# A change to a kernel

A Trainium2 kernel in raw Bass. Each change is traced through the code before it is run; then its result is given, and at the end why.

## The inputs

From the reference program:

~~~python
D_MODEL = 1024
BATCH = 1
SEQ = 512
DEPTH = 2
DEC_BATCH = 1
DEC_SEQ = 32
PAST_LEN = 256
CHUNK = 64
A_PAST_CHUNKS = 8
N_HEADS_A = 8
HEAD_DIM_A = 64
REL_MIN = -(CHUNK - 1)
REL_MAX = 2 * CHUNK
N_REL = REL_MAX - REL_MIN + 1
N_HEADS_B = 4
HEAD_K_B = 64
HEAD_V_B = 128
GATE_RANK = 16
GATE_NORM = 16.0
CONV_W = 31
D_FF = 4 * D_MODEL
N_AB_LAYERS = (DEPTH + 1) // 2
N_C_LAYERS = DEPTH // 2
EPS = 1e-6
WA = N_HEADS_A * HEAD_DIM_A
KB = N_HEADS_B * HEAD_K_B
VB = N_HEADS_B * HEAD_V_B
P_AB = 3 * WA + 2 * KB + 2 * VB + GATE_RANK
kernel_name = "chunk_band_gla_conformer_hybrid_step"
_drawn_inputs = setup_inputs
def setup_inputs(seed: int = 0) -> dict:
    key = jax.random.key(seed)
    ks = jax.random.split(key, 32)
    def nrm(k, shape, scale):
        return jax.random.normal(k, shape, jnp.float32) * scale
    la_len = min(A_PAST_CHUNKS * CHUNK, PAST_LEN)
    return {
        "x_prompt": nrm(ks[0], (BATCH, SEQ, D_MODEL), 1.0),
        "x_sample": nrm(ks[1], (DEC_BATCH, DEC_SEQ, D_MODEL), 1.0),
        "cache_a_k": nrm(ks[2], (N_AB_LAYERS, DEC_BATCH, la_len, N_HEADS_A, HEAD_DIM_A), 1.0),
        "cache_a_v": nrm(ks[3], (N_AB_LAYERS, DEC_BATCH, la_len, N_HEADS_A, HEAD_DIM_A), 1.0),
        "state_b": nrm(ks[4], (N_AB_LAYERS, DEC_BATCH, N_HEADS_B, HEAD_K_B, HEAD_V_B), 0.5),
        "cache_c": nrm(ks[5], (N_C_LAYERS, DEC_BATCH, CONV_W - 1, D_MODEL), 0.5),
        "norm_mix_g": 1.0 + nrm(ks[6], (DEPTH, D_MODEL), 0.02),
        "norm_ffn_g": 1.0 + nrm(ks[7], (DEPTH, D_MODEL), 0.02),
        "w_in_ab": nrm(ks[8], (N_AB_LAYERS, D_MODEL, P_AB), D_MODEL ** -0.5),
        "a_q_norm_g": 1.0 + nrm(ks[9], (N_AB_LAYERS, HEAD_DIM_A), 0.02),
        "a_k_norm_g": 1.0 + nrm(ks[10], (N_AB_LAYERS, HEAD_DIM_A), 0.02),
        "a_rel_bias": nrm(ks[11], (N_AB_LAYERS, N_HEADS_A, N_REL), 0.5),
        "b_gate_w_up": nrm(ks[12], (N_AB_LAYERS, GATE_RANK, KB), GATE_RANK ** -0.5),
        "b_gate_b": nrm(ks[13], (N_AB_LAYERS, KB), 0.1),
        "b_out_norm_g": 1.0 + nrm(ks[14], (N_AB_LAYERS, HEAD_V_B), 0.02),
        "w_out_ab": nrm(ks[15], (N_AB_LAYERS, D_MODEL, D_MODEL), D_MODEL ** -0.5),
        "c_w_pw1": nrm(ks[16], (N_C_LAYERS, D_MODEL, 2 * D_MODEL), D_MODEL ** -0.5),
        "c_b_pw1": nrm(ks[17], (N_C_LAYERS, 2 * D_MODEL), 0.02),
        "c_w_dw": nrm(ks[18], (N_C_LAYERS, CONV_W, D_MODEL), CONV_W ** -0.5),
        "c_b_dw": nrm(ks[19], (N_C_LAYERS, D_MODEL), 0.02),
        "c_ln_g": 1.0 + nrm(ks[20], (N_C_LAYERS, D_MODEL), 0.02),
        "c_ln_b": nrm(ks[21], (N_C_LAYERS, D_MODEL), 0.02),
        "c_w_pw2": nrm(ks[22], (N_C_LAYERS, D_MODEL, D_MODEL), D_MODEL ** -0.5),
        "c_b_pw2": nrm(ks[23], (N_C_LAYERS, D_MODEL), 0.02),
        "w_ffn_up": nrm(ks[24], (DEPTH, D_MODEL, D_FF), D_MODEL ** -0.5),
        "w_ffn_down": nrm(ks[25], (DEPTH, D_FF, D_MODEL), D_FF ** -0.5),
    }
def setup_inputs(seed=0):
    import zlib
    import numpy as np
    out = dict(_drawn_inputs(seed))
    spreads = {}
    factors = {'a_q_norm_g': 111.813,
     'b_out_norm_g': 16.531,
     'c_b_dw': 3.75,
     'c_ln_g': 141.157,
     'c_ln_b': 126.556,
     'c_b_pw2': 96.759,
     'norm_ffn_g': 5.043,
     'a_rel_bias': 4.889}
    for name, (base, spread) in spreads.items():
        noise = np.random.default_rng([zlib.crc32(name.encode()), seed]).standard_normal(out[name].shape)
        drawn = base * np.exp(spread * noise) if base else spread * noise
        out[name] = __import__('jax').numpy.asarray(drawn.astype(out[name].dtype))
    for name, factor in factors.items():
        out[name] = (out[name] * factor).astype(out[name].dtype)
    return out
~~~

## The kernel

This version passes the check below. Parts that the changes do not touch are left out, as marked.

~~~python
from contextlib import ExitStack
import concourse.bass as bass
from concourse import mybir
F32 = mybir.dt.float32
F32R = mybir.dt.float32r
ACT = mybir.ActivationFunctionType
ALU = mybir.AluOpType
AX = mybir.AxisListType
P = 128
D = 1024
KT = D // P
SEQ, DEC = 512, 32
TOK = SEQ + DEC
HALF = TOK // 2
TT = SEQ // P
NF = 4 * D // D
CHUNK = 64
HA, DA = 8, 64
HB, DKB, DVB = 4, 64, 128
PAST = 256
NREL = 192
RANK = 16
# ... lines 23 to 29 stand in the diff
U_IN, U_OUT, U_FFN0 = 0, 12, 16
U_PW1 = U_FFN0 + 8 * NF
U_PW2 = U_PW1 + 8
U_FFN1 = U_PW2 + 4
U_END = U_FFN1 + 8 * NF
FFN_ORDER = [("up", 0)] + [s for c in range(1, NF) for s in (("up", c), ("down", c - 1))] + [("down", NF - 1)]
# ... lines 36 to 41 left out
def tile0(u):
    return 8 + 2 * u + (2 if u >= U_PW2 else 0)
def levels():
    return [64 >> n for n in range(7)]
def hybrid_kernel(nc, x_prompt, x_sample, cache_a_k, cache_a_v, state_b, cache_c, norm_mix_g, norm_ffn_g,
# ... lines 47 to 50 left out
    ctx = ExitStack()
    def sb(stack, name, shape, dt=F32):
        return stack.enter_context(nc.sbuf_tensor(name, shape, dt))
    def sem(name):
        return ctx.enter_context(nc.semaphore(name))
    resid = sb(ctx, "resid", [P, KT, TOK])
    with ExitStack() as over:
        w_raw = sb(over, "w_raw", [P, 2, KT, 256])
    lev0 = sb(ctx, "lev0", [P, 2 * KT * 256])[:, 0:7 * TOK].rearrange("p (l t) -> p l t", l=7)
    with ExitStack() as over:
# ... lines 61 to 64 left out
    lev1 = sb(ctx, "lev1", [P, 2, 2 * KT * 256])[:, 0, 0:7 * TOK].rearrange("p (l t) -> p l t", l=7)
    ident = sb(ctx, "ident", [P, P])
    ones = sb(ctx, "ones", [P, P])
    mean_d = sb(ctx, "mean_d", [P, P])
    mean_ha = sb(ctx, "mean_ha", [P, P])
    masks = sb(ctx, "masks", [P, 8, P])
    vec_rows = sb(ctx, "vec_rows", [V_N, P])
    vecs = sb(ctx, "vecs", [P, V_N])
# ... lines 73 to 80 stand in the diff
    state_s = sb(ctx, "state_s", [P, 2, DVB])
    sq = sb(ctx, "sq", [P, 2, CW])
    sumsq = sb(ctx, "sumsq", [P, TOK])
    rstd = sb(ctx, "rstd", [P, CW])
    xn = sb(ctx, "xn", [P, 3, TOK])
    small = sb(ctx, "small", [P, 16])
    no_use = sb(ctx, "no_use", [P, 1])
    with ExitStack() as over:
# ... lines 89 to 97 left out
    with ExitStack() as over:
        vb_rows = sb(over, "vb_rows", [P, TT + 1, HB * DVB])
        kd_rows = sb(over, "kd_rows", [P, TT + 1, HB * DKB])
    with ExitStack() as over:
        sb(over, "under_x", [P, 2, KT, TOK])
# ... lines 103 to 108 stand in the diff
            lr = sb(mix, "lr", [RANK, TOK])
            with ExitStack() as part:
                qk_sq = sb(part, "qk_sq", [P, 8, TOK])
                wlr = sb(part, "wlr", [P, KT, RANK])
                wlr_h = sb(part, "wlr_h", [P, KT, P], F32R)
                wlr_l = sb(part, "wlr_l", [P, KT, P], F32R)
            with ExitStack() as part:
                bias = sb(part, "bias", [P, 4, 512])
                cv_rows = sb(part, "cv_rows", [P, 2, HA * DA])
                probs = sb(part, "probs", [P, 6, 512])
                mean_row = sb(part, "mean_row", [P, 2 * P])
                pick_row = sb(part, "pick_row", [P, HB, P])
            with ExitStack() as part:
                sb(part, "under_pair", [P, 3072])
                pair = sb(part, "pair", [P, 2, 2, P])
        with ExitStack() as mix:
# ... lines 125 to 135 stand in the diff
    r_tok = xn[:, 0, :]
    lev = (lev0, lev1)
    kd, qe = sq[:, :, 0:TOK], xn[:, 1:3, :]
    prob, prob_T = probs[:, 0:4, :], probs[:, 4:6, :]
    ck_rows, k_rows = bias[:, 2:4, :], probs[:, 0:TT + 1, :]
# ... lines 141 to 150 left out
    ps = ctx.enter_context(nc.psum_tensor("ps", [P, 8, 512], F32))
# ... lines 152 to 158 left out
    def sum_ps(n, w=HALF):
        return ps[:, 4 + 2 * n:6 + 2 * n, 0:w]
# ... lines 161 to 166 left out
    x_landed = [sem(f"x_landed{c}") for c in range(TT + 1)]
    gains_landed, rows_landed = sem("gains_landed"), sem("rows_landed")
    late_landed = sem("late_landed")
    w_landed = [sem("w_landed0"), sem("w_landed1")]
    w_hi, w_lo = sem("w_hi"), sem("w_lo")
    consts = sem("consts")
    gains_T, gains_ready = sem("gains_T"), sem("gains_ready")
    r_ready = sem("r_ready")
    vec_T = sem("vec_T")
    vec_ready = sem("vec_ready")
    gemm_done = sem("gemm_done")
    slot_free = [sem("slot_free0"), sem("slot_free1")]
    sq_ready, sumsq_step, ms_ready, std_ready, rstd_ready = (sem(n) for n in (
        "sq_ready", "sumsq_step", "ms_ready", "std_ready", "rstd_ready"))
    xn_ready, xh_ready, xl_ready = sem("xn_ready"), sem("xh_ready"), sem("xl_ready")
    relu2_done, hidh_done, hidl_done = sem("relu2_done"), sem("hidh_done"), sem("hidl_done")
    wlr_hi, wlr_lo = sem("wlr_hi"), sem("wlr_lo")
    qk_sq_ready, qk_ms, qk_std, qk_norm = (sem(n) for n in ("qk_sq_ready", "qk_ms", "qk_std", "qk_norm"))
    resid_saved, resid_back = sem("resid_saved"), sem("resid_back")
    lev_ready = [sem("lev_ready0"), sem("lev_ready1")]
    rel_built, rel_stored, bias_landed, bias_ready = (sem(n) for n in (
        "rel_built", "rel_stored", "bias_landed", "bias_ready"))
    lr_done, lr_ready, gate_done, gate_abs, gate_min, gate_ln, bt_ready, eb_ready = (sem(n) for n in (
        "lr_done", "lr_ready", "gate_done", "gate_abs", "gate_min", "gate_ln", "bt_ready", "eb_ready"))
    rows_T = sem("rows_T")
    rows_out = [sem("rows_out_a"), sem("rows_out_v")]
    inverse_ready = sem("inverse_ready")
    silu_done, rows_made = sem("silu_done"), sem("rows_made")
    pair_zero, masks_ready, corners_ready = (sem(n) for n in ("pair_zero", "masks_ready", "corners_ready"))
    score_done, score_read, nmax_ready, exp_done, prob_ready, probT_done, probT_ready, o_done, o_copied = (
        sem(n) for n in ("score_done", "score_read", "nmax_ready", "exp_done", "prob_ready", "probT_done",
                         "probT_ready", "o_done", "o_copied"))
    lev_diff, lev_exp, kd_diff, kd_exp, kd_ready, kd_T, kd_rows_ready = (sem(n) for n in (
        "lev_diff", "lev_exp", "kd_diff", "kd_exp", "kd_ready", "kd_T", "kd_rows_ready"))
    pairs_done, picked, kv_done, state_ready, ob_done, ob_ready = (sem(n) for n in (
# ... lines 202 to 213 stand in the diff
    stored = sem("stored")
    def sum_flat(n):
        return ps[:, 4 + 2 * n:6 + 2 * n, :].rearrange("p a b -> p (a b)")
    TURNS = 5 * HA // 2
    def head(n):
# ... lines 219 to 244 left out
    CH = CW // 2
    def cv_half(c):
        return slice(c * CH, (c + 1) * CH)
# ... lines 248 to 253 left out
    def cv_sq_of(j):
        return sq[:, j // 2 % 2, cv_half(j % 2)]
# ... lines 256 to 260 left out
    def _(sp):
        xp = x_prompt[0].rearrange("(c p) d -> c p d", p=P)
        for c in range(TT):
            sp.dma_start(x_rows[:, c, :], xp[c]).then_inc(x_landed[c], 16)
        sp.dma_start(x_rows[0:DEC, TT, :], x_sample[0]).then_inc(x_landed[TT], 16)
        def load_parameters():
            for at, n, src in ((V_B1, 16, as_rows(c_b_pw1)), (V_BDW, 8, as_rows(c_b_dw)), (V_LNG, 8, as_rows(c_ln_g)),
                               (V_LNB, 8, as_rows(c_ln_b)), (V_B2, 8, as_rows(c_b_pw2)), (V_GB, 2, as_rows(b_gate_b)),
                               (V_ON, 1, b_out_norm_g)):
                sp.dma_start(vec_rows[at:at + n, :], src).then_inc(rows_landed, 16)
            for at, src in ((V_QG, a_q_norm_g), (V_KG, a_k_norm_g)):
                for b in range(2):
# ... lines 273 to 278 stand in the diff
            sp.dma_start(state_s[:], state_b[0, 0].rearrange("(a b) k v -> (b k) a v", b=2)).then_inc(rows_landed, 16)
        def stream(u0, units, source, first=False):
            if first:
                for s in range(2):
                    sp.dma_start(w_raw[:, s], source(s)).then_inc(w_landed[s], 16)
                    if s == 0:
                        load_parameters()
            with sp.Fori(1 if first else 0, units // 2) as i:
                for s in range(2):
                    sp.wait_ge(w_lo, i * 2 + (u0 + s - 1))
                    sp.dma_start(w_raw[:, s], source(i * 2 + s)).then_inc(w_landed[s], 16)
        def columns(w, at=0):
            v = w_view(w)
            return lambda n: v[:, :, bass.ds(n * 256 + at, 256)]
        def ffn(layer, u0):
            for n, (way, c) in enumerate(FFN_ORDER):
                src = (columns(w_ffn_up[layer], c * D) if way == "up"
                       else columns(w_ffn_down[layer][c * D:(c + 1) * D, :]))
                stream(u0 + 4 * n, 4, src)
        stream(U_IN, 12, columns(w_in_ab[0]), first=True)
        sp.wait_ge(pairs_done, 10)
# ... lines 300 to 305 left out
        for k in range(KT):
            sp.wait_ge(y_stage, 2 * (k + 1))
            sp.dma_start(yp[:, :, k * P:(k + 1) * P], y_rows[:, k % 2, 0:TT, :]).then_inc(y_stored[k % 2], 16)
            sp.dma_start(y_sample[0][:, k * P:(k + 1) * P], y_rows[0:DEC, k % 2, TT, :])\
                .then_inc(y_stored[k % 2], 16)
        for n in range(2):
            sp.wait_ge(y_stored[n], 32 * (KT // 2))
    @block.gpsimd
    def _(pool):
# ... lines 315 to 331 left out
        def sum_squares(n, k, parity, first):
# ... lines 333 to 335 left out
            else:
                pool.wait_ge(sumsq_step, k + 8 * n)
                pool.tensor_tensor(sumsq[:], sumsq[:], sq[:, parity, 0:TOK], ALU.add).then_inc(sumsq_step, 1)
# ... lines 339 to 381 left out
        def store_rows(rows, prompt, sample):
            pool.dma_start(prompt[0, 0].rearrange("(c p) h d -> p c (h d)", p=P), rows[:, 0:TT, :])\
                .then_inc(stored, 16)
            pool.dma_start(sample[0, 0].rearrange("t h d -> t (h d)"), rows[0:DEC, TT, :]).then_inc(stored, 16)
# ... lines 386 to 401 left out
        pool.dma_start(sb_prompt[0, 0].rearrange("(a b) k v -> (b k) a v", b=2), state[:]).then_inc(stored, 16)
        pool.dma_start(sb_sample[0, 0].rearrange("(a b) k v -> (b k) a v", b=2), state_s[:]).then_inc(stored, 16)
        sum_all(1)
        sum_all(2)
        pool.wait_ge(gemm_done, tile0(U_PW1))
# ... lines 407 to 412 stand in the diff
        pool.dma_start(cc_sample[0, 0], ccn[:, 1, :]).then_inc(stored, 16)
        sum_all(3)
        pool.wait_ge(stored, 16 * 8)
    @block.scalar
    def _(act):
# ... lines 418 to 422 left out
        for at, src in ((V_MIX, norm_mix_g), (V_FFN, norm_ffn_g)):
            act.dma_start(vec_rows[at:at + 16, :], as_rows(src)).then_inc(gains_landed, 16)
        def split_hi(u, i, d):
            s = d % 2
            act.wait_ge(w_landed[s], i * 16 + 16 * (u // 2 + d // 2 + 1))
            if not (u == 0 and isinstance(i, int) and i == 0 and d < 2):
                act.wait_ge(gemm_done, i * 2 * 2 + (tile0(u + d - 2) + 2))
            act.activation(w_h[s][:], w_raw[:, s], ACT.Copy).then_inc(w_hi, 1)
# ... lines 431 to 441 left out
        def square(n, k, parity, ready, at):
            act.wait_ge(ready, at)
# ... lines 444 to 446 left out
        def resid_tile(k):
            return resid[:, k, :] if isinstance(k, int) else \
                resid[:, bass.ds(k, 1), :].rearrange("p o t -> p (o t)")
        def hi_gain(x0, xh, k, gain, ready, at):
            act.wait_ge(ready, at)
            act.activation(xh[:, k, :] if isinstance(k, int) else
                           xh[:, bass.ds(k, 1), :].rearrange("p o t -> p (o t)"), resid_tile(k), ACT.Copy,
                           scale=vecs[:, bass.ds(k + gain, 1)]).then_inc(xh_ready, 1)
        def frame_std(n):
            act.wait_ge(ms_ready, n + 1)
            act.activation(halves(sumsq[:]), sum_ps(0), ACT.Sqrt, bias=eps[:, 0:1]).then_inc(std_ready, 1)
        act.wait_ge(consts, 1)
        act.wait_ge(gains_ready, 1)
        for k in range(KT):
            hi_gain(0, x_h, k, V_MIX, slot_free[k % 2], k // 2 + 1)
            if k == 3:
# ... lines 463 to 469 stand in the diff
            for k in range(KT):
                act.wait_ge(xn_ready, k + 1)
                act.activation(x_h[:, k, :], xn[:, k % 3, :], ACT.Copy).then_inc(xh_ready, 1)
        def square_qk(u, m):
            act.wait_ge(slot_free[m], tile0(u) // 2 + 1)
            act.activation(qk_sq[:, 2 * u + m, :], proj[:, 2 * u + m, :], ACT.Square).then_inc(qk_sq_ready, 1)
        def std_qk(t):
            act.wait_ge(qk_ms, t + 1)
            act.wait_ge(qk_norm, t + 2)
            act.activation(halves(sumsq[:]), sum_ps(t % 2), ACT.Sqrt, bias=eps[:, 0:1]).then_inc(qk_std, 1)
        def copy_rows(g):
# ... lines 481 to 484 left out
            act.activation(dst, src, ACT.Copy).then_inc(rows_out[0], 1)
        def gate_logs():
            for n in range(2):
                act.wait_ge(gate_done, n + 1)
                own(act.activation(halves(gl_a[:, n, :]), sum_ps(n), ACT.Abs, bias=vecs[:, V_GB + n:V_GB + n + 1]))
                act.activation(gl_a[:, n, :], gl_a[:, n, :], ACT.Exp, scale=-1.0).then_inc(gate_abs, 1)
# ... lines 491 to 530 left out
        def exp_level(g, group):
# ... lines 532 to 534 left out
            act.activation(z, z, ACT.Exp, scale=1.0 / 16).then_inc(lev_exp, 1)
        for t in range(TURNS + 3):
# ... lines 537 to 545 left out
            if t == 6:
                act.wait_ge(bt_ready, 10)
                act.activation(eb, bt, ACT.Exp, scale=1.0 / 16).then_inc(eb_ready, 1)
            if t == 7:
                for g in range(2):
                    act.wait_ge(kd_diff, g + 1)
                    act.activation(kd[:, g, :], kd[:, g, :], ACT.Exp, scale=1.0 / 16).then_inc(kd_exp, 1)
# ... lines 553 to 603 left out
        for k in range(KT):
# ... lines 605 to 617 left out
            act.activation(x_h[:, k, :], src, ACT.Copy).then_inc(xh_ready, 1)
        def squares_of(n, u0, gain=None):
            def evacuate(i, s):
                for m in range(2):
                    k, at = i * 4 + (2 * s + m), i * 2 + (tile0(u0 + s) // 2 + 1)
# ... lines 623 to 627 left out
        def hidden(layer, c, u0):
            base = 4 * 8 * layer + 8 * c
            def evacuate(i, s):
                for m in range(2):
                    act.wait_ge(slot_free[m], i * 2 + (tile0(u0 + s) // 2 + 1))
                    act.activation(relu2[:, m, :], relu[:, m, :], ACT.Square).then_inc(relu2_done, 1)
                    act.wait_ge(relu2_done, i * 4 + (base + 2 * s + m + 1))
                    act.activation(hid_h[c % 2][:, bass.ds(i * 4 + (2 * s + m), 1), :].rearrange("p o t -> p (o t)"),
                                   relu2[:, m, :], ACT.Copy).then_inc(hidh_done, 1)
            return evacuate
        def ffn(layer, u0, last):
            for n, (way, c) in enumerate(FFN_ORDER):
# ... lines 640 to 645 left out
                    last(u)
        ffn(0, U_FFN0, lambda u: phase(u, 4, squares_of(2, u)))
        norm(2, X_MIX1)
        def gate(i, s):
            m = i * 2 + s
# ... lines 651 to 670 stand in the diff
                gate(i, s)
                split_hi(U_PW1, i, s + 2)
                diagonals(i, s)
# ... lines 674 to 683 stand in the diff
        act.activation(ccn[:, 1, :], flat(1)[0:PAD, :], ACT.Copy).then_inc(slot_free[1], 1)
        act.activation(no_use[:], eps[:], ACT.Sqrt)
        def cv_deviation(c):
            act.wait_ge(cv_var, KT * (c + 1))
            act.activation(rstd[:, cv_half(c)], sum_ps(1, CH)[:, c, :], ACT.Sqrt, bias=eps[:, 0:1]).then_inc(cv_std, 1)
        for j in range(2 * KT):
# ... lines 690 to 693 left out
            act.activation(cv_sq_of(j), cv[:, k, cv_half(c)], ACT.Square).then_inc(cv_sq, 1)
# ... lines 695 to 697 left out
        for j in range(2 * KT):
            c, k = j // KT, j % KT
            act.wait_ge(cv_norm, j + 1)
            if j >= 3 and c == 0:
                act.wait_ge(cv_lo, j - 2)
# ... lines 703 to 706 left out
            act.activation(x_h[:, k, cv_span(c)], xn[:, j % 3, cv_span(c)], ACT.Copy).then_inc(cv_hi, 1)
        act.wait_ge(stored, 16 * 8)
        phase(U_PW2, 4, squares_of(3, U_PW2, V_FFN + 8))
        def y_out(u):
            for i in range(2):
                for s in range(2):
                    if u + 2 * i + s + 1 < U_END:
                        split_hi(u, i, s + 1)
                    for m in range(2):
# ... lines 716 to 720 left out
                        act.activation(y_rows[:, k % 2, 0:TT, :], b[:, 0:SEQ].rearrange("p (c f) -> p c f", f=P),
                                       ACT.Copy).then_inc(y_stage, 1)
                        act.activation(y_rows[0:DEC, k % 2, TT, :], b[0:DEC, 512:512 + P], ACT.Copy)\
# ... lines 724 to 726 left out
    def _(pe):
        pe.wait_ge(gains_landed, 32)
        pe.wait_ge(consts, 1)
        pe.transpose(ps[:, 4, 0:V_B1], vec_rows[0:V_B1, :], ident[0:V_B1, 0:V_B1]).then_inc(gains_T, 1)
        for k in range(KT):
            if k >= 2:
                pe.wait_ge(slot_free[k % 2], k // 2)
            for c in range(TT + 1):
                if k == 0:
                    pe.wait_ge(x_landed[c], 16)
                M = width(c)
# ... lines 738 to 747 stand in the diff
        ins.then_inc(vec_T, 1)
        def keep_clock(n, bank):
            any_bits = ones[:].bitcast(mybir.dt.bfloat16)
            for _ in range(n):
                pe.matmul(ps[:, bank, 0:2 * P], any_bits[:, 0:P], any_bits, start=True, stop=True)
        def mean_of(dst, src, w, n=HALF, start=True, stop=True):
            for a in range(2):
                ins = pe.matmul(dst[:, a, :], w[:], src[:, a * n:(a + 1) * n], start=start, stop=stop)
            return ins
        def norm(n):
            pe.wait_ge(sumsq_step, 8 * (n + 1))
            mean_of(sum_ps(0), sumsq, mean_d).then_inc(ms_ready, 1)
        def tile(s, m, xh, xl, ready=None):
            for k in range(KT):
                if ready:
                    ready(k)
                w = slice(m * P, (m + 1) * P)
                for q, (a, b) in enumerate(((w_h, xh), (w_h, xl), (w_l, xh))):
# ... lines 766 to 769 left out
        def unit(u0, i, s, xh, xl, ready=None, between=None):
            pe.wait_ge(w_lo, i * 2 + (u0 + s + 1))
            for m in range(2):
                pe.wait_ge(slot_free[m], i * 2 + tile0(u0 + s) // 2)
# ... lines 774 to 776 left out
        def together(u0, s, xh, xl, ready):
            pe.wait_ge(w_lo, u0 + s + 1)
            for m in range(2):
                pe.wait_ge(slot_free[m], tile0(u0 + s) // 2)
# ... lines 781 to 790 left out
        def by_halves(u0, s, xh, xl, ready):
            pe.wait_ge(w_lo, u0 + s + 1)
            for m in range(2):
                pe.wait_ge(slot_free[m], tile0(u0 + s) // 2)
# ... lines 795 to 818 left out
        def qk_mean(t):
            pe.wait_ge(qk_sq_ready, t + 1)
            pe.wait_ge(qk_norm, t + 1)
            mean_of(sum_ps(t % 2), qk_sq[:, t, :], mean_ha).then_inc(qk_ms, 1)
# ... lines 823 to 847 left out
        def gates():
# ... lines 849 to 853 left out
            for n in range(2):
                mean_of(sum_ps(n), lr, gate_w[:, n * P:(n + 1) * P]).then_inc(gate_done, 1)
# ... lines 856 to 863 left out
        pe.wait_ge(slot_free[1], tile0(6) // 2)
# ... lines 865 to 871 left out
        def project_step(j):
# ... lines 873 to 875 left out
            if k == 0:
                pe.wait_ge(slot_free[m], tile0(u) // 2)
# ... lines 878 to 884 left out
        def scores(t):
# ... lines 886 to 889 left out
            for k, at, nk in parts:
                for e in range(2):
                    n, rows = 2 * t + e, slice(e * DA, (e + 1) * DA)
# ... lines 893 to 911 left out
        def values(t):
# ... lines 913 to 918 left out
            for j, w in tiles:
                rows = v_rows[0:w, j, :] if c < TT else (cv_rows[:, j, :] if j < 2 else v_rows[0:w, TT, :])
# ... lines 921 to 928 left out
        for t in range(TURNS + 2):
            steps = list(range(64 * t // TURNS, 64 * (t + 1) // TURNS)) if t < TURNS else []
            if t >= 2:
                turn(2 * t - 4)
                if t == TURNS:
                    pe.wait_ge(slot_free[0], tile0(U_OUT) // 2)
# ... lines 935 to 945 left out
            elif t > TURNS:
                pe.wait_ge(slot_free[1], tile0(U_OUT) // 2)
# ... lines 948 to 955 left out
        def pairs(d):
# ... lines 957 to 960 left out
            for half in range(2):
# ... lines 962 to 966 left out
                for n in range(4 * half + (0 if c < TT or half else 2), 4 * half + 4):
                    for b in range(2):
                        rows = slice(b * DKB, (b + 1) * DKB)
# ... lines 970 to 1035 left out
        def concat(k):
            if k == 3:
                pe.wait_ge(ob_rstd, 1)
                for h in range(HB):
                    if h >= 2:
                        pe.wait_ge(ob_cat, h - 1)
                    mean_of(sum_ps(1 - h % 2), rstd, pick_row[:, h, :]).then_inc(ob_spread, 1)
# ... lines 1043 to 1048 left out
        def ffn(layer, u0, x0, last):
            for n, (way, c) in enumerate(FFN_ORDER):
                u = u0 + 4 * n
                if way == "up":
# ... lines 1053 to 1056 left out
                    continue
# ... lines 1058 to 1063 left out
        keep_clock(28, 6)
        norm(2)
        keep_clock(60, 6)
        def gated(i, d):
            s = d % 2
            pe.wait_ge(w_lo, i * 2 + (U_PW1 + d + 1))
            for m in range(2):
                pe.wait_ge(slot_free[m], i * 2 + tile0(U_PW1 + d) // 2)
                first = isinstance(i, int) and i + d + m == 0
                tile(s, m, x_h, x_l, (lambda k: pe.wait_ge(xl_ready, X_MIX1 + k + 1)) if first else None)
# ... lines 1074 to 1106 stand in the diff
            at = SEQ if n == 0 else SEQ + PAD + DEC
# ... lines 1108 to 1128 stand in the diff
            for s in range(2):
                unit(U_PW2, i, s, x_h, x_l)
        def last_down(u, h, l):
            def rows_of(k):
                pe.wait_ge(y_ready, k + 1)
                if k >= 2:
                    pe.wait_ge(y_stage, 2 * (k - 1))
                for c in range(TT + 1):
                    ins = pe.transpose(sum_flat(k % 2)[0:width(c), c * P:(c + 1) * P], y_fin[:, k % 2, frames(c)],
                                       ident[:])
                ins.then_inc(y_T, 1)
            for i in range(2):
                for s in range(2):
                    pe.wait_ge(w_lo, u + 2 * i + s + 1)
                    for m in range(2):
                        k = 4 * i + 2 * s + m
                        pe.wait_ge(slot_free[m], tile0(u + 2 * i + s) // 2)
# ... lines 1146 to 1151 left out
    def _(dve):
# ... lines 1153 to 1159 left out
        dve.engine_nop().then_inc(conv_ready, 1)
        dve.engine_nop().then_inc(taps_done, 2)
# ... lines 1162 to 1164 left out
        def split_lo(u, i, d):
            s = d % 2
            dve.wait_ge(w_hi, i * 2 + (u + d + 1))
            dve.tensor_tensor(w_l[s][:], w_raw[:, s], w_h[s][:].bitcast(F32), ALU.subtract).then_inc(w_lo, 1)
# ... lines 1169 to 1179 left out
        def lo_gain(k, x0, xl, xh, gain):
            dve.wait_ge(xh_ready, k + (x0 + 1))
            r, l, h = at(resid, k), at(xl, k), at(xh, k).bitcast(F32)
            dve.scalar_tensor_tensor(out=l, in0=r, scalar=vecs[:, bass.ds(k + gain, 1)], in1=h,
                                     op0=ALU.mult, op1=ALU.subtract).then_inc(xl_ready, 1)
# ... lines 1185 to 1188 left out
        def lo(k, x0, src):
            dve.wait_ge(xh_ready, x0 + k + 1)
            dve.tensor_tensor(x_l[:, k, :], src, x_h[:, k, :].bitcast(F32), ALU.subtract).then_inc(xl_ready, 1)
        def norm(n, x0, gain):
            dve.wait_ge(std_ready, n + 1)
            own(dve.reciprocal(rstd[:, 0:TOK], sumsq[:]))
            for k in range(KT + 1):
                if k < KT:
                    if k >= 3:
                        dve.wait_ge(xl_ready, x0 + k - 2)
                    dve.scalar_tensor_tensor(out=xn[:, k % 3, :], in0=resid[:, k, :],
                                             scalar=vecs[:, gain + k:gain + k + 1], in1=rstd[:, 0:TOK],
                                             op0=ALU.mult, op1=ALU.mult).then_inc(xn_ready, 1)
                if k >= 1:
                    lo(k - 1, x0, xn[:, (k - 1) % 3, :])
        def at(tensor, t):
            return tensor[:, t, :] if isinstance(t, int) else tensor[:, bass.ds(t, 1), :].rearrange("p o t -> p (o t)")
        for k in range(KT + 1):
            if k < KT:
                dve.wait_ge(gemm_done, k + 1)
                dve.tensor_copy(resid[:, k, :], flat(k % 2)[:, 0:TOK]).then_inc(slot_free[k % 2], 1)
            if k == 5:
                split_lo(0, 0, 0)
            if k:
                dve.wait_ge(slot_free[(k - 1) % 2], (k + 1) // 2)
                lo_gain(k - 1, X_MIX0, x_l, x_h, V_MIX)
        dve.wait_ge(vec_T, 1)
        own(dve.tensor_copy(vecs[:, V_B1:V_N], ps[:, 7, V_B1:V_N]))
        for k in range(4):
            dve.tensor_scalar(g_qk[:, k:k + 1], vecs[:, V_QG:V_QG + 1], DA ** -0.5, None, ALU.mult)
# ... lines 1219 to 1233 stand in the diff
        def scaled(u, m):
            dve.wait_ge(gemm_done, tile0(u) + m + 1)
            out = proj[:, 2 * u + m, :]
            if u < 2:
                out = out[:, ::-1]
            if u == 6:
                dve.scalar_tensor_tensor(out=halves(out), in0=slot(m), scalar=DKB ** -0.5, in1=halves(r_tok),
                                         op0=ALU.mult, op1=ALU.mult).then_inc(slot_free[m], 1)
                return
            dve.tensor_tensor(halves(out), slot(m), halves(r_tok), ALU.mult).then_inc(slot_free[m], 1)
        def norm_qk(t):
# ... lines 1245 to 1247 left out
            dve.scalar_tensor_tensor(out=proj[:, t, :], in0=proj[:, t, :], scalar=g_qk[:, t:t + 1],
                                     in1=rstd[:, 0:TOK], op0=ALU.mult, op1=ALU.mult).then_inc(qk_norm, 1)
# ... lines 1250 to 1281 left out
        def biased(n):
# ... lines 1283 to 1291 left out
            dve.tensor_tensor_reduce(prob[0:M, b, 0:nk], ps[0:M, 4 + n % 2, 0:nk], bias[0:M, h % 4, first:first + nk],
                                     1.0, -3.0e38, ALU.add, ALU.max, small[0:M, b:b + 1]).then_inc(score_read, 1)
# ... lines 1294 to 1312 left out
        def cumulated(g):
# ... lines 1314 to 1316 left out
            for c in range(TT + 1):
                dve.tensor_tensor_scan(bt[:, g, frames(c)], ones[:, 0:width(c)], gl_b[:, g, frames(c)], 0.0,
                                       ALU.mult, ALU.add).then_inc(bt_ready, 1)
# ... lines 1320 to 1326 left out
        def decayed(g):
# ... lines 1328 to 1330 left out
            dve.tensor_tensor(qe[:, g, :], proj[:, T_QB + g, :], eb[:, g, :], ALU.mult).then_inc(kd_ready, 1)
# ... lines 1332 to 1348 left out
        for t in range(TURNS + 2):
# ... lines 1350 to 1378 left out
            if 16 <= t < 19:
                if t == 16:
                    dve.wait_ge(gemm_done, tile0(11))
# ... lines 1382 to 1410 left out
        def new_state(m):
# ... lines 1412 to 1418 left out
            else:
                last = frames(c).stop - 1
                dve.scalar_tensor_tensor(out=st, in0=st, scalar=eb[b:b + DKB, h // 2, last:last + 1], in1=kv,
                                         op0=ALU.mult, op1=ALU.add).then_inc(state_ready, 1)
        def gated_ob(h):
# ... lines 1424 to 1426 left out
            dve.scalar_tensor_tensor(out=o, in0=o, scalar=vecs[:, V_ON:V_ON + 1], in1=proj[:, T_GB + h, :],
                                     op0=ALU.mult, op1=ALU.mult).then_inc(ob_gated, 1)
# ... lines 1429 to 1446 left out
        for h in range(HB + 1):
            if h < HB:
                dve.wait_ge(ob_spread, h + 1)
                o = halves(proj[:, T_VB + h, :])
                dve.tensor_tensor(o, sum_ps(1 - h % 2), o, ALU.mult).then_inc(ob_cat, 1)
# ... lines 1452 to 1454 left out
        def add_resid(u0, bias_at=None, x0=None, gain=None):
            def evacuate(i, s):
                for m in range(2):
                    k = i * 4 + (2 * s + m)
                    dve.wait_ge(gemm_done, i * 4 + (tile0(u0 + s) + m + 1))
                    r = halves(at(resid, k))
                    if bias_at is None:
                        dve.tensor_tensor(r, slot(m), r, ALU.add).then_inc(slot_free[m], 1)
                    else:
                        dve.scalar_tensor_tensor(out=r, in0=slot(m), scalar=vecs[:, bass.ds(k + bias_at, 1)], in1=r,
                                                 op0=ALU.add, op1=ALU.add).then_inc(slot_free[m], 1)
# ... lines 1466 to 1469 left out
        def hidden(layer, c, u0):
            base = 32 * layer + 8 * c
            def evacuate(i, s):
                for m in range(2):
                    t = i * 4 + (2 * s + m)
                    dve.wait_ge(gemm_done, i * 4 + (tile0(u0 + s) + m + 1))
                    dve.wait_ge(hidl_done, t + base + 1)
                    dve.scalar_tensor_tensor(out=halves(relu[:, m, :]), in0=slot(m), scalar=0.0, in1=halves(r_tok),
                                             op0=ALU.max, op1=ALU.mult).then_inc(slot_free[m], 1)
                    dve.wait_ge(hidh_done, t + (base + 1))
                    dve.tensor_tensor(at(hid_l[c % 2], t), relu2[:, m, :], at(hid_h[c % 2], t).bitcast(F32),
                                      ALU.subtract).then_inc(hidl_done, 1)
# ... lines 1482 to 1494 left out
        dve.wait_ge(glu_edges, 3)
        def glu_conv(i, s):
            m = i * 2 + s
            dve.wait_ge(slot_free[0], m + (tile0(U_PW1) // 2 + 1))
            dve.wait_ge(gemm_done, i * 4 + (tile0(U_PW1 + s) + 2))
            u = at(glu, m)
            for to, ps_part, frames_ in ((PAD, ps[:, 2, 0:HALF], slice(0, HALF)),
                                         (PAD + HALF, ps[:, 3, 0:SEQ - HALF], slice(HALF, SEQ)),
                                         (2 * PAD + SEQ, ps[:, 3, SEQ - HALF:HALF], slice(SEQ, TOK))):
                n = frames_.stop - frames_.start
                ins = dve.scalar_tensor_tensor(out=u[:, to:to + n], in0=ps_part,
                                               scalar=vecs[:, bass.ds(m + V_B1, 1)], in1=sig[:, s, frames_],
                                               op0=ALU.add, op1=ALU.mult)
            ins.then_inc(slot_free[1], 1)
            dve.wait_ge(slot_free[1], m + (tile0(U_PW1) // 2 + 1))
            y, odd = at(cv, m), rstd[:]
            w = w_dw[:].rearrange("p k c -> p (k c)")
            taps = range(PE_TAPS, CONV)
            for n, t in enumerate(taps):
                if n == 8 and not (isinstance(m, int) and m == KT - 1):
                    split_lo(U_PW1, i, s + 2)
                to = (y, odd)[n % 2]
                tap = w[:, bass.ds(m * CONV + t, 1)]
                src = u[:, t:t + CW]
                if n == 0:
                    ins = dve.tensor_scalar(y, src, tap, vecs[:, bass.ds(m + V_BDW, 1)], ALU.mult, ALU.add)
# ... lines 1521 to 1540 stand in the diff
            for s in range(2):
                glu_conv(i, s)
        glu_conv(KT // 2 - 1, 0)
        glu_conv(KT // 2 - 1, 1)
        for c in range(2):
# ... lines 1546 to 1552 stand in the diff
            own(dve.reciprocal(rstd[:, cv_half(c)], rstd[:, cv_half(c)]))
        def cv_scaled(j):
            c, k = j // KT, j % KT
            for to, of in cv_frames(c):
                y = cv[:, k, of]
                ins = dve.tensor_tensor(y if c == 0 else xn[:, j % 3, to], y, rstd[:, of], ALU.mult)
# ... lines 1559 to 1563 left out
        for j in range(2 * KT):
            dve.wait_ge(cv_hi, j + 1)
            l, src, h = (a[:, n, cv_span(j // KT)] for a, n in ((x_l, j % KT), (xn, j % 3), (x_h, j % KT)))
            dve.tensor_tensor(l, src, h.bitcast(F32), ALU.subtract).then_inc(cv_lo, 1)
            if j + 2 < 2 * KT:
                if j + 2 >= KT:
                    dve.wait_ge(cv_lo, j)
# ... lines 1571 to 1573 left out
        def y_out(u):
            for i in range(2):
                for s in range(2):
                    if u + 2 * i + s + 1 < U_END:
                        split_lo(u, i, s + 1)
                    for m in range(2):
                        k = 4 * i + 2 * s + m
                        dve.wait_ge(gemm_done, tile0(u + 2 * i + s) + m + 1)
# ... lines 1582 to 1586 left out
                        dve.engine_nop().then_inc(slot_free[m], 1)
# ... lines 1588 to 1616 left out
~~~

## The check

Each version is built for the chip and then run in the instruction-level simulator with its race detector on. The run must end, and the outputs must be finite and agree with the reference within bounds. A version can fail by a data race, a semaphore race, a deadlock, NaN or inf, wrong values, a read of memory that it has not written, or a refusal by the build. The simulator fills memory that was never written with NaN and refuses most reads of bytes that still belong to an earlier tile.

## Change 1, to the kernel above

~~~diff
--- before.py
+++ after.py
@@ -23,7 +23,8 @@
 CONV = 31
 PAD = CONV - 1
 CW = SEQ + PAD + DEC + 2
-PE_TAPS = 11
+PE_TAPS = 14
+PAIRS = PE_TAPS // 2
 FW = PAD + CW
 EPS = 1e-6
 NEG = -1e30
@@ -73,8 +74,7 @@
     g_qk = sb(ctx, "g_qk", [P, 8])
     eps = sb(ctx, "eps", [P, 1])
     w_dw = sb(ctx, "w_dw", [P, KT, CONV])
-    w_dw_h = sb(ctx, "w_dw_h", [P, KT, PE_TAPS], F32R)
-    w_dw_l = sb(ctx, "w_dw_l", [P, KT, PE_TAPS])
+    dw_swap = sb(ctx, "dw_swap", [P, KT, PAIRS])
     cc_T = sb(ctx, "cc_T", [P, KT, PAD])
     gate_w = sb(ctx, "gate_w", [RANK, HB * DKB])
     state = sb(ctx, "state", [P, 2, DVB])
@@ -103,6 +103,7 @@
         with ExitStack() as mix:
             x_rows = sb(mix, "x_rows", [P, TT + 1, D])
             dw_rows = sb(mix, "dw_rows", [CONV, D])
+            dw_cross = sb(mix, "dw_cross", [PAIRS, D])
             cc_rows = sb(mix, "cc_rows", [PAD, D])
         with ExitStack() as mix:
             proj = sb(mix, "proj", [P, N_PROJ, TOK])
@@ -125,11 +126,9 @@
             glu = sb(mix, "glu", [P, KT, FW])
             cv = sb(mix, "cv", [P, KT, CW])
             sig = sb(mix, "sig", [P, 2, TOK])
-            glu_h = sb(mix, "glu_h", [P, 2, FW], F32R)
-            glu_l = sb(mix, "glu_l", [P, 2, FW], F32R)
-            with ExitStack() as part:
-                diag_h = sb(part, "diag_h", [P, 2, PE_TAPS, P], F32R)
-                diag_l = sb(part, "diag_l", [P, 2, PE_TAPS, P], F32R)
+            glu_swap = sb(mix, "glu_swap", [P, 2, FW])
+            diag = sb(mix, "diag", [P, 2, PE_TAPS, P // 2])
+            fold = sb(mix, "fold", [P, P // 2])
             ccn = sb(mix, "ccn", [PAD, 2, D])
         y_rows = sb(over, "y_rows", [P, 2, TT + 1, P])
         y_fin = sb(over, "y_fin", [P, 2, TOK])
@@ -202,12 +201,11 @@
         "pairs_done", "picked", "kv_done", "state_ready", "ob_done", "ob_ready"))
     ob_sq, ob_gated, ob_ms, ob_std, ob_rstd, ob_spread, ob_cat = (sem(n) for n in (
         "ob_sq", "ob_gated", "ob_ms", "ob_std", "ob_rstd", "ob_spread", "ob_cat"))
-    w_dw_hi, w_dw_lo, glu_hi, glu_lo, diag_ready, taps_done = (
-        sem(n) for n in ("w_dw_hi", "w_dw_lo", "glu_hi", "glu_lo", "diag_ready", "taps_done"))
+    diag_ready, taps_done = sem("diag_ready"), sem("taps_done")
     glu_edges, conv_step, conv_ready, cvmean, cv_centred, cv_sq, cv_var, cv_std, cv_norm, cv_silu = (
         sem(n) for n in ("glu_edges", "conv_step", "conv_ready", "cvmean", "cv_centred", "cv_sq",
                          "cv_var", "cv_std", "cv_norm", "cv_silu"))
-    cv_hi, cv_lo = sem("cv_hi"), sem("cv_lo")
+    cv_hi, cv_lo, swapped = sem("cv_hi"), sem("cv_lo"), [sem("swapped0"), sem("swapped1")]
     y_ready, y_T, y_stage = sem("y_ready"), sem("y_T"), sem("y_stage")
     y_stored = [sem("y_stored0"), sem("y_stored1")]
     a_step, v_step, p_step = sem("a_step"), sem("v_step"), sem("p_step")
@@ -273,6 +271,10 @@
                     sp.dma_start(vec_rows[at:at + 1, b * DA:(b + 1) * DA], src).then_inc(rows_landed, 16)
             sp.dma_start(wlr[:], w_view(w_in_ab[0])[:, :, N_PROJ * P:N_PROJ * P + RANK]).then_inc(rows_landed, 16)
             sp.dma_start(dw_rows[:], c_w_dw[0]).then_inc(rows_landed, 16)
+            for h in range(2):
+                to, of = (a.rearrange("t (k h c) -> t k h c", h=2, c=P // 2) for a in (
+                    dw_cross[:], c_w_dw[0, PAIRS:PE_TAPS]))
+                sp.dma_start(to[:, :, h, :], of[:, :, 1 - h, :]).then_inc(rows_landed, 16)
             sp.dma_start(cc_rows[:], cache_c[0, 0]).then_inc(rows_landed, 16)
             sp.dma_start(gate_w[:], b_gate_w_up[0]).then_inc(rows_landed, 16)
             sp.dma_start(rel, a_rel_bias[0]).then_inc(rows_landed, 16)
@@ -407,6 +409,13 @@
         pool.memset(glu[:, :, 0:PAD], 0.0).then_inc(glu_edges, 1)
         pool.tensor_copy(glu[:, :, PAD + SEQ:PAD + SEQ + PAD], cc_T[:]).then_inc(glu_edges, 1)
         pool.memset(glu[:, :, FW - 2:FW], 0.0).then_inc(glu_edges, 1)
+        pool.tensor_tensor(fold[:], ident[:, 0:P // 2], ident[:, P // 2:P], ALU.add).then_inc(glu_edges, 1)
+        for m in range(KT):
+            pool.wait_ge(slot_free[1], m + (tile0(U_PW1) // 2 + 1))
+            pool.wait_ge(taps_done, m + 1)
+            for b in range(2):
+                to, of = slice(b * (P // 2), (b + 1) * (P // 2)), slice((1 - b) * (P // 2), (2 - b) * (P // 2))
+                pool.dma_start(glu_swap[to, m % 2, :], glu[of, m, :]).then_inc(swapped[m % 2], 16)
         pool.wait_ge(slot_free[0], tile0(U_PW2) // 2)
         pool.wait_ge(slot_free[1], tile0(U_PW2) // 2)
         pool.dma_start(cc_prompt[0, 0], ccn[:, 0, :]).then_inc(stored, 16)
@@ -463,7 +472,6 @@
                 split_hi(0, 0, 0)
             square(0, k, k % 2, slot_free[k % 2], k // 2 + 1)
         act.wait_ge(vec_ready, 1)
-        act.activation(w_dw_h[:], w_dw[:, :, 0:PE_TAPS], ACT.Copy).then_inc(w_dw_hi, 1)
         act.activation(wlr_h[:, :, 0:RANK], wlr[:], ACT.Copy).then_inc(wlr_hi, 1)
         def norm(n, x0):
             frame_std(n)
@@ -651,20 +659,15 @@
             act.wait_ge(gemm_done, i * 4 + (tile0(U_PW1 + s) + 1))
             act.activation(halves(sig[:, s, :]), slot(0), ACT.Sigmoid,
                            bias=vecs[:, bass.ds(i * 2 + (V_B1 + 8 + s), 1)]).then_inc(slot_free[0], 1)
-            act.wait_ge(taps_done, m + 1)
-            act.wait_ge(slot_free[1], m + (tile0(U_PW1) // 2 + 1))
-            act.activation(glu_h[:, s, :], glu[:, bass.ds(m, 1), :].rearrange("p o t -> p (o t)"), ACT.Copy)\
-                .then_inc(glu_hi, 1)
         def diagonals(i, s):
             m = i * 2 + s
+            act.wait_ge(taps_done, m + 1)
             for t in range(PE_TAPS):
-                for part, w in ((diag_h, w_dw_h[:].bitcast(F32)), (diag_l, w_dw_l[:])):
-                    w = w.rearrange("p k c -> p (k c)")
-                    ins = act.activation(part[:, s, t, :], ident[:], ACT.Identity,
-                                         scale=w[:, bass.ds(m * PE_TAPS + t, 1)])
+                w, at = (w_dw, m * CONV + t) if t < PAIRS else (dw_swap, m * PAIRS + (t - PAIRS))
+                ins = act.activation(diag[:, s, t, :], fold[:], ACT.Identity,
+                                     scale=w[:].rearrange("p k c -> p (k c)")[:, bass.ds(at, 1)])
             ins.then_inc(diag_ready, 1)
-        act.wait_ge(w_dw_lo, 1)
-        act.wait_ge(glu_edges, 3)
+        act.wait_ge(glu_edges, 4)
         split_hi(U_PW1, 0, 1)
         with act.Fori(0, KT // 2 - 1) as i:
             for s in range(2):
@@ -674,10 +677,8 @@
         gate(KT // 2 - 1, 0)
         split_hi(U_PW1, KT // 2 - 1, 2)
         diagonals(KT // 2 - 1, 0)
-        act.wait_ge(taps_done, KT)
         diagonals(KT // 2 - 1, 1)
         gate(KT // 2 - 1, 1)
-        act.wait_ge(taps_done, KT + 2)
         act.wait_ge(gemm_done, tile0(U_PW2) - 1)
         act.activation(ccn[:, 0, :], flat(0)[0:PAD, :], ACT.Copy).then_inc(slot_free[0], 1)
         act.wait_ge(gemm_done, tile0(U_PW2))
@@ -738,10 +739,13 @@
                 ins = pe.transpose(flat(k % 2)[:, c * P:c * P + M], x_rows[0:M, c, k * P:(k + 1) * P],
                                    ident[0:M, 0:M])
             ins.then_inc(gemm_done, 1)
-        pe.wait_ge(rows_landed, 16 * 17)
+        pe.wait_ge(rows_landed, 16 * 19)
         pe.transpose(ps[:, 7, 0:V_N], vec_rows[:], ident[0:V_N, 0:V_N]).then_inc(vec_T, 1)
         for k in range(KT):
             ins = pe.transpose(ps[:, 5, k * CONV:(k + 1) * CONV], dw_rows[:, k * P:(k + 1) * P], ident[0:CONV, 0:CONV])
+        for k in range(KT):
+            at = KT * CONV + k * PAIRS
+            ins = pe.transpose(ps[:, 5, at:at + PAIRS], dw_cross[:, k * P:(k + 1) * P], ident[0:PAIRS, 0:PAIRS])
         ins.then_inc(vec_T, 1)
         for k in range(KT):
             ins = pe.transpose(ps[:, 6, k * PAD:(k + 1) * PAD], cc_rows[:, k * P:(k + 1) * P], ident[0:PAD, 0:PAD])
@@ -1074,33 +1078,39 @@
         def add_taps(i, d):
             m, s = i * 2 + d, d % 2
             pe.wait_ge(diag_ready, m + 1)
-            pe.wait_ge(glu_lo, m + 1)
+            pe.wait_ge(slot_free[1], m + (tile0(U_PW1) // 2 + 1))
+            pe.wait_ge(swapped[s], (i + d // 2) * 32 + 32)
             pe.wait_ge(conv_ready, m + 1)
-            for t in range(PE_TAPS):
-                for q, (a, b) in enumerate(((diag_h, glu_h), (diag_h, glu_l), (diag_l, glu_h))):
-                    for c in range(2):
-                        at = t + c * (CW // 2)
-                        ins = pe.matmul(sum_ps(1, CW // 2)[:, c, :], a[:, s, t, :], b[:, s, at:at + CW // 2],
-                                        start=(t == 0 and q == 0), stop=(t == PE_TAPS - 1 and q == 2))
+            x = glu[:, m, :]
+            for t in range(PAIRS):
+                for c in range(2):
+                    for across in range(2):
+                        for r in range(2):
+                            rows, to = (slice(h * (P // 2), (h + 1) * (P // 2)) for h in (r, 1 - r if across else r))
+                            tap = t + PAIRS * across
+                            at = tap + c * CH
+                            src = glu_swap[rows, s, at:at + CH] if across else x[rows, at:at + CH]
+                            ins = pe.matmul(sum_ps(r, CH)[to, c, :], diag[rows, s, tap, :], src,
+                                            start=(t == 0), stop=(t == PAIRS - 1))
             ins.then_inc(taps_done, 1)
-        def add_mean(i, d, start=False, stop=False):
-            pe.wait_ge(conv_ready, i * 2 + (d + 2))
-            src = cv[:, bass.ds(i * 2 + d, 1), :].rearrange("p o t -> p (o t)")
-            return mean_of(sum_ps(0, CW // 2), src, mean_d, CW // 2, start, stop)
+        cv_mean = ps[:, 0:2, 0:CH]
+        def add_mean(k):
+            pe.wait_ge(conv_ready, k + 2)
+            for c in range(2):
+                ins = pe.matmul(cv_mean[:, c, :], mean_d[:], cv[:, k, cv_half(c)], start=(k == 0), stop=(k == KT - 1))
+                if k == KT - 1:
+                    ins.then_inc(cvmean, 1)
         gated(0, 0)
         gated(0, 1)
         add_taps(0, 0)
         gated(0, 2)
         add_taps(0, 1)
-        add_mean(0, 0, start=True)
-        with pe.Fori(1, KT // 2 - 1) as i:
+        for i in range(1, KT // 2 - 1):
             for s in range(2):
                 gated(i, s + 1)
                 add_taps(i, s)
-                add_mean(i, s - 1)
         gated(KT // 2 - 1, 1)
         add_taps(KT // 2 - 1, 0)
-        add_mean(KT // 2 - 1, -1)
         for n in range(2):
             pe.wait_ge(slot_free[n], tile0(U_PW2) // 2 - 1)
         for n in range(2):
@@ -1108,21 +1118,21 @@
             for k in range(KT):
                 ins = pe.transpose(flat(n)[0:PAD, k * P:(k + 1) * P], glu[:, k, at:at + PAD], ident[:])
             ins.then_inc(gemm_done, 1)
+        pe.wait_ge(slot_free[0], tile0(U_PW2) // 2)
+        for k in range(KT - 2):
+            add_mean(k)
         add_taps(KT // 2 - 1, 1)
-        add_mean(KT // 2 - 1, 0)
-        pe.wait_ge(conv_ready, KT + 1)
-        for c in range(2):
-            pe.matmul(sum_ps(0, CH)[:, c, :], mean_d[:], cv[:, KT - 1, cv_half(c)], start=False, stop=True)\
-                .then_inc(cvmean, 1)
-        pe.wait_ge(slot_free[0], tile0(U_PW2) // 2)
+        add_mean(KT - 2)
+        pe.wait_ge(slot_free[1], tile0(U_PW2) // 2)
+        add_mean(KT - 1)
         for j in range(2 * KT):
             c, k = j // KT, j % KT
             if j == 0:
-                keep_clock(8, 0)
+                keep_clock(8, 2)
             pe.wait_ge(cv_sq, j + 1)
             pe.matmul(sum_ps(1, CH)[:, c, :], mean_d[:], cv_sq_of(j), start=(k == 0), stop=(k == KT - 1))\
                 .then_inc(cv_var, 1)
-        keep_clock(30, 0)
+        keep_clock(30, 2)
         by_halves(U_PW2, 0, x_h, x_l, lambda t, k: pe.wait_ge(cv_lo, t * KT + k + 1))
         unit(U_PW2, 0, 1, x_h, x_l)
         with pe.Fori(1, 2) as i:
@@ -1219,15 +1229,13 @@
             dve.tensor_copy(g_qk[:, 4 + k:5 + k], vecs[:, V_KG:V_KG + 1])
         dve.wait_ge(vec_T, 2)
         dve.tensor_copy(w_dw[:].rearrange("p k c -> p (k c)"), ps[:, 5, 0:KT * CONV])
+        dve.tensor_copy(dw_swap[:].rearrange("p k c -> p (k c)"), ps[:, 5, KT * CONV:KT * (CONV + PAIRS)])
         dve.wait_ge(vec_T, 3)
         dve.tensor_copy(cc_T[:].rearrange("p k c -> p (k c)"), ps[:, 6, 0:KT * PAD]).then_inc(vec_ready, 1)
         near = 384 + NREL - 1
         dve.tensor_copy(rel_u[:, 0, 0:383], rel[:, NREL - 1:NREL].to_broadcast((HA, 383))).then_inc(rel_built, 1)
         dve.tensor_copy(rel_u[:, 0, 383:near], rel[:, ::-1]).then_inc(rel_built, 1)
         dve.tensor_copy(rel_u[:, 0, near:640], rel[:, 0:1].to_broadcast((HA, 640 - near))).then_inc(rel_built, 1)
-        dve.wait_ge(w_dw_hi, 1)
-        dve.tensor_tensor(w_dw_l[:], w_dw[:, :, 0:PE_TAPS], w_dw_h[:].bitcast(F32), ALU.subtract)\
-            .then_inc(w_dw_lo, 1)
         dve.wait_ge(wlr_hi, 1)
         dve.tensor_tensor(wlr_l[:, :, 0:RANK], wlr[:], wlr_h[:, :, 0:RANK].bitcast(F32), ALU.subtract)\
             .then_inc(wlr_lo, 1)
@@ -1521,20 +1529,16 @@
                 elif n == 1:
                     dve.wait_ge(conv_ready, m + 1)
                     ins = dve.tensor_scalar(odd, src, tap, None, ALU.mult)
-                    ins.then_inc(conv_step, 1)
-                    dve.wait_ge(glu_hi, m + 1)
-                    dve.tensor_tensor(glu_l[:, s, :], u, glu_h[:, s, :].bitcast(F32), ALU.subtract)\
-                        .then_inc(glu_lo, 1)
-                    continue
                 else:
-                    dve.wait_ge(conv_step, m * (len(taps) + 1) + (n - 1))
+                    dve.wait_ge(conv_step, m * (len(taps) + 2) + (n - 1))
                     ins = dve.scalar_tensor_tensor(out=to, in0=src, scalar=tap, in1=to, op0=ALU.mult, op1=ALU.add)
                 ins.then_inc(conv_step, 1)
             dve.wait_ge(taps_done, m + 3)
-            dve.wait_ge(conv_step, m * (len(taps) + 1) + len(taps))
-            yh = y.rearrange("p (a t) -> p a t", a=2)
-            dve.tensor_tensor(yh, sum_ps(1, CW // 2), yh, ALU.add).then_inc(conv_step, 1)
-            dve.wait_ge(conv_step, m * (len(taps) + 1) + (len(taps) + 1))
+            dve.wait_ge(conv_step, m * (len(taps) + 2) + len(taps))
+            for n, sums in enumerate((y, odd)):
+                sums = sums.rearrange("p (a t) -> p a t", a=2)
+                dve.tensor_tensor(sums, sum_ps(n, CH), sums, ALU.add).then_inc(conv_step, 1)
+            dve.wait_ge(conv_step, m * (len(taps) + 2) + (len(taps) + 2))
             dve.tensor_tensor(y, y, odd, ALU.add).then_inc(conv_ready, 1)
         split_lo(U_PW1, 0, 1)
         with dve.Fori(0, KT // 2 - 1) as i:
@@ -1546,7 +1550,7 @@
             dve.wait_ge(cvmean, c + 1)
             for k in range(KT):
                 y = cv[:, k, cv_half(c)]
-                dve.scalar_tensor_tensor(out=y, in0=sum_ps(0, CH)[:, c, :], scalar=-1.0, in1=y, op0=ALU.mult,
+                dve.scalar_tensor_tensor(out=y, in0=ps[:, c, 0:CH], scalar=-1.0, in1=y, op0=ALU.mult,
                                          op1=ALU.add).then_inc(cv_centred, 1)
         def cv_inverse(c):
             dve.wait_ge(cv_std, c + 1)
~~~

### Trace

**Step 1. Hunks in order.**
- Constants: `PE_TAPS` 11 to 14, new `PAIRS` = 7.
- `w_dw_h`/`w_dw_l` go; `dw_swap [P, 8, 7]` is added.
- `dw_cross [7, 1024]` sits between `dw_rows` and `cc_rows`.
- `glu_h`, `glu_l`, `diag_h`, `diag_l` go; `glu_swap`, `diag [P,2,14,64]` and `fold [P,64]` are added; `ccn` moves.
- Semaphores: six become two, plus `swapped[2]`.
- SP: two more loads on `rows_landed`.
- Pool: `fold`, then per m two SBUF-to-SBUF DMAs into `glu_swap`.
- ACT: splits removed, `diagonals` from `fold`, `glu_edges` 4, two `taps_done` waits dropped.
- PE: `rows_landed` 19, `dw_cross` transposes in bank 5, `add_taps` in 64x64 tiles on banks 4 to 7, static loop, mean in banks 0 and 1, `keep_clock` in bank 2.
- DVE: `dw_swap` copy, `conv_step` arithmetic, two PSUM sums, mean read from `ps[:, c]`.

**Step 2. Is the weight for the crossed taps the right one?** For h = 0, `dw_cross[t, k*128+c]` takes `c_w_dw[0, 7+t, k*128+64+c]`; h = 1 takes the reverse. After the transpose, `dw_swap[p,k,t]` = w[7+t] at channel p xor 64. `fold[p,j]` is 1 where p mod 64 = j, so `diag[p,s,tap,j]` is a diagonal per half. With `across`, rows r of `glu_swap` hold channels of half 1-r, the weight belongs to half 1-r, and `to` is half 1-r. All three agree. Straight taps 0..6 use `w_dw[m*31+t]`; crossed use `m*7+(t-7)`. DVE takes `range(14, 31)`. All 31 taps occur once.

**Step 3. Parameter loads and bank 5.** Two DMAs raise the full count from 17 to 19 times 16, and PE waits `16 * 19`. The transposes reach column 248+56 = 304, below 512. The second loop rebinds `ins`, but PE matmuls complete in order, so the last one's `vec_T` covers the first eight. DVE copies both parts after `vec_T` 2 and before its `vec_ready`.

**Step 4. Space.** The first mix ends at 20480+3x4096 = 32768 bytes; `proj` beside it, if it has about 24 tiles, is longer. The transposes of `cc_rows` precede the unit matmuls on PE, and the tiles of `proj` over these rows are written only after `gemm_done` of those. In the conv mix: 19392+18432+4352+4848+7168+256 = 54448, then `ccn` to about 62640; the old diagonals ended at about 74400. Smaller. Formerly `ccn` lay over `diag_h`, which explains `act.wait_ge(taps_done, KT + 2)`. Now `ccn` overlaps no diagonal, so that removed wait protects nothing.

**Step 5. Is `fold` ready and safely placed?** It is written after `pool.wait_ge(gemm_done, tile0(U_PW1))`, when ffn 0's matmuls have read their operands. Its inputs are `ident` halves in the free dimension, both from partition 0. ACT waits `glu_edges` 4. DVE still waits 3: could the fold increment stand in for an edge? Each Q7 core runs its queue in order and completion needs all eight, so the fourth cannot complete before the third. Closed.

**Step 6. Do the swap DMAs read finished bytes?** Pool waits `slot_free[1] >= m + base + 1`, raised by DVE's last write of glu tile m. DVE passed `glu_edges` 3 first, so the edges are ordered transitively. Coverage is 0..30, 30..302, 302..542, 542..572, 572..604, 604..606: all 606 columns. Overwriting: slot m%2 waits `taps_done, m + 1`. The count starts at 2, so m = 2 needs 3, tap group 0; m = 7 needs 8, group 5. That is the previous user.

**Step 7. `swapped` counts.** Each m adds 32 to its own parity. PE waits 32 for m = 0 and 1, 64 for m = 2, 128 for m = 7. The next pair on that parity starts only after the group that waited on the former pair, so a count can be met by one set only.

**Step 8. `add_taps` banks.** r = 0 writes `sum_ps(0)`, banks 4 and 5; r = 1 writes banks 6 and 7. The PSUM page lets column tiles share a bank but not row tiles; here each row tile has its own banks. `start` at t = 0 appears once per bank and half, and the zero region is per quadrant, so the other half's bits stay. K = 64 and M = 64 start at 0 or 64, which are legal tile positions. The last column read is 13+288+288 = 589, under 606.

**Step 9. Banks 4 and 5 against earlier and later readers.** Norm 2's sums there are read by ACT before `std_ready`; `gated(0,0)` waits `xl_ready`, which follows it. For m, `conv_ready, m + 1` follows both DVE sums of m-1. Since m = 0 has the nop increment, it starts.

**Step 10. DVE steps.** 17 taps increment 17 times, the `continue` is gone, the two sums make 19 = `len(taps) + 2`. n = 2 waits base+1 (y), n = 3 base+2 (odd). The sums wait base+17, the final add base+19. For m = 1 the base is 19. `rstd` as `odd` waits `conv_ready, m + 1` before reuse. Consistent.

**Step 11. Removed ACT waits in `gate`: may `sig[:, s]` be overwritten early?** Gate m waits gemm of unit m slot 0. That tile follows unit m-1 slot 1 on PE, which waited `slot_free[1] >= base + m - 1`, meaning glu(m-2) has read `sig`. Ordered. `diag` has its own `taps_done, m + 1`.

**Step 12. Mean in banks 0 and 1.** Transposes of `glu` go through banks 0 to 3. ACT's copy of `flat(0)` raises `slot_free[0]` to `tile0(U_PW2)//2`, which PE awaits before `add_mean(0)`. k = 5 needs `conv_ready` 7, k = 7 needs 9. The group stays open across `add_taps(3,1)`, which touches other banks. `keep_clock(8, 2)` follows the `slot_free[1]` wait, so ACT's read of banks 2 and 3 is over. DVE reads bank 0 while PE may write bank 1: separate banks. `by_halves` reuses banks 0 and 1 whose `slot_free` is already met; is the mean read finished? PE has waited `cv_sq` 16, and `cv_lo` follows all centring. Closed.

**Step 13. Deadlock at the tail.** PE waits glu 7, which follows DVE's conv 6, which needs taps 6, issued already. ACT's diagonals 7 needs taps 5. `gate(3,1)` needs unit 7, issued before taps 6. Then ccn 0 needs only PE's transposes. Pool m = 7 needs glu 7 and taps 5. No cycle. The static loop (i = 1, 2) issues units 3 to 6 and taps 2 to 5.

**Step 14. Weighing.** No fault stands. Plain fp32 operands replace the split, so precision should not fall. The riskiest access is the Pool DMA into `glu_swap`, closed by `pe.wait_ge(swapped[s], ...)` and `pool.wait_ge(taps_done, m + 1)`. Some risk lies in left-out lines, such as other `rows_landed` waiters. The forecast is a pass.

Verdict before the run: it passes the check (chance of passing: 84 in 100).

### Result

The version passed the check. It also gave the right result on a Trainium2 chip.

## Why change 1 passed

A near version deadlocked:

~~~text
DeadlockException: Deadlock detected!
simulate(): machine quiescent with 5 timeline(s) still parked — deadlock:
  Core 0: PE waits for ACT, ACT waits for PE.
  The program has branches, so an instruction said to be still to come may never run.
  Core 0: PE is stuck at I-9091 (EventSemaphore, just before kernel.py:1102): slot_free0 (Sem119) is 60 and must be >= 61. ACT I-2423 (Activation, kernel.py:685) would add 1, but comes 1 instruction after I-2422, where ACT is stuck; 22 more instructions would add to it.
[cut]
~~~

From that version to this one:

~~~diff
--- before.py
+++ after.py
@@ -678,8 +678,6 @@
         split_hi(U_PW1, KT // 2 - 1, 2)
         diagonals(KT // 2 - 1, 0)
-        act.wait_ge(taps_done, KT)
         diagonals(KT // 2 - 1, 1)
         gate(KT // 2 - 1, 1)
-        act.wait_ge(taps_done, KT + 2)
         act.wait_ge(gemm_done, tile0(U_PW2) - 1)
         act.activation(ccn[:, 0, :], flat(0)[0:PAD, :], ACT.Copy).then_inc(slot_free[0], 1)
~~~

The tail of the convolution could most easily have broken. `cv_mean` now uses banks 0 and 1, so PE executes `pe.wait_ge(slot_free[0], tile0(U_PW2) // 2)` before `add_mean(0)` and before `add_taps(KT // 2 - 1, 1)`. With `U_PW2` = 56, `tile0` is 122 and the target is 61. The increment from 60 to 61 is ACT's copy into `ccn[:, 0, :]`.

In the near version ACT first waits `taps_done, KT + 2` = 10. `taps_done` starts at 2 and gains one per group, so 10 needs the eighth group, which PE issues only after its own wait. That is the cycle. The message agrees: PE stuck with `slot_free0` at 60 of 61, and ACT I-2423, which would add one, just behind I-2422, where ACT is stuck. That I-2422 is the `KT + 2` wait is likely, as the message does not name it.

Without that wait, ACT needs only `gemm_done, tile0(U_PW2) - 1`, from PE transposes issued before PE's wait. In the kernel before the change the same ACT wait was safe because PE issued the last `add_taps` before waiting on `slot_free[0]`. It kept `ccn` off the diagonals it overlaid, and `ccn` now has its own bytes. The removed `KT` wait equals the `m + 1` = 8 wait inside `diagonals` for m = 7. The rule, an order that forms no wait cycle, comes from the code and the message.

The trace in hindsight. The forecast was right. Step 13 decided it with "ccn 0 needs only PE's transposes", and step 4 showed why the `KT + 2` wait could go, though the trace never noted that keeping it would deadlock.

Two statements are false. Step 1, "two `taps_done` waits dropped": three go (one in `gate`, then `KT` and `KT + 2`), and one is added in `diagonals`. Step 8, "The last column read is 13+288+288 = 589": 589 is the exclusive end, and the last column is 588.

Step 12 rests on left-out lines for `flat` and for what precedes the `cv_sq` increment. The pass settles the doubt about other `rows_landed` waiters for the checker, and the chip run gave the right result.

To carry over. When a PE wait on a slot's release is moved ahead of a matmul group, check whether the engine that releases the slot still waits for that group. When such a wait is removed, check that the buffer it guarded no longer shares bytes.
